# A change to a kernel

A Trainium2 kernel in Tile. Each change is traced through the code before it is run; then its result is given, and at the end why.

## The inputs

From the reference program:

~~~python
D_MODEL = 1024
BATCH = 1
SEQ = 256
DEPTH = 2
D_FF = 2816
HEAD_DIM = 64
N_Q_HEADS = 16
N_KV_HEADS = 2
Q_PER_KV = N_Q_HEADS // N_KV_HEADS
ATTN_WIDTH = N_Q_HEADS * HEAD_DIM
KV_WIDTH = N_KV_HEADS * HEAD_DIM
WINDOW = 128
ATTN_BLOCK = 128
SGU_CHUNK = 128
SGU_GROUPS = 8
SGU_GROUP_CH = 128
SGU_WIDTH = SGU_GROUPS * SGU_GROUP_CH
IN_SPLIT_SIZES = (ATTN_WIDTH, KV_WIDTH, KV_WIDTH, SGU_WIDTH, SGU_WIDTH, D_MODEL, D_MODEL)
IN_WIDTH = sum(IN_SPLIT_SIZES)
IN_SPLIT_POINTS = tuple(int(p) for p in np.cumsum(IN_SPLIT_SIZES)[:-1])
RMS_EPS = 1e-6
LN_EPS = 1e-5
MASK_VALUE = -1e30
kernel_name = "hybrid_swa_sink_gmlp_macaron_sandwich"
_drawn_inputs = setup_inputs
def setup_inputs(seed: int = 0) -> dict:
    key = jax.random.key(seed)
    ks = iter(jax.random.split(key, 32))
    f32 = jnp.float32
    def nrm(shape, fan_in, scale=1.0):
        return jax.random.normal(next(ks), shape, f32) * (scale * fan_in ** -0.5)
    def gain(shape):
        return 1.0 + 0.05 * jax.random.normal(next(ks), shape, f32)
    L, D = DEPTH, D_MODEL
    return {
        "x": jax.random.normal(next(ks), (BATCH, SEQ, D), f32),
        "ffn1_pre_g": gain((L, D)),
        "ffn1_w1": nrm((L, D, 2 * D_FF), D),
        "ffn1_w2": nrm((L, D_FF, D), D_FF),
        "ffn1_post_g": gain((L, D)),
        "mix_pre_g": gain((L, D)),
        "w_in": nrm((L, D, IN_WIDTH), D),
        "attn_sinks": 0.5 * jax.random.normal(next(ks), (L, N_Q_HEADS), f32),
        "sgu_ln_g": gain((L, SGU_WIDTH)),
        "sgu_ln_b": 0.02 * jax.random.normal(next(ks), (L, SGU_WIDTH), f32),
        "sgu_w": nrm((L, SGU_GROUPS, SGU_CHUNK, SGU_CHUNK), SGU_CHUNK, 0.5),
        "sgu_b": gain((L, SGU_GROUPS, SGU_CHUNK)),
        "w_attn_branch": nrm((L, ATTN_WIDTH, D), ATTN_WIDTH),
        "w_sgu_branch": nrm((L, SGU_WIDTH, D), SGU_WIDTH),
        "w_out": nrm((L, D, D), D),
        "mix_post_g": gain((L, D)),
        "ffn2_pre_g": gain((L, D)),
        "ffn2_w1": nrm((L, D, 2 * D_FF), D),
        "ffn2_w2": nrm((L, D_FF, D), D_FF),
        "ffn2_post_g": gain((L, D)),
    }
def setup_inputs(seed=0):
    import zlib
    import numpy as np
    out = dict(_drawn_inputs(seed))
    spreads = {}
    factors = {'attn_sinks': 4.665, 'sgu_ln_g': 3.855, 'sgu_ln_b': 8.0}
    for name, (base, spread) in spreads.items():
        noise = np.random.default_rng([zlib.crc32(name.encode()), seed]).standard_normal(out[name].shape)
        drawn = base * np.exp(spread * noise) if base else spread * noise
        out[name] = __import__('jax').numpy.asarray(drawn.astype(out[name].dtype))
    for name, factor in factors.items():
        out[name] = (out[name] * factor).astype(out[name].dtype)
    return out
~~~

## The kernel

This version passes the check below. Parts that the changes do not touch are left out, as marked.

~~~python
from contextlib import ExitStack
import concourse.bass as bass
import concourse.tile as tile
from concourse import mybir
from concourse._compat import with_exitstack
from concourse.masks import make_identity
F32 = mybir.dt.float32
F32R = mybir.dt.float32r
I32 = mybir.dt.int32
AF = mybir.ActivationFunctionType
ALU = mybir.AluOpType
PSUM = bass.MemoryType.PSUM
P = 128
D = 1024
KD = D // P
S = 256
NT = S // P
F = 2816
FC = F // P
FA = 4
DEPTH = 2
NH = 16
NKV = 2
HD = 64
G = 8
RMS_EPS = 1e-6
LN_EPS = 1e-5
MASK = -1e30
RING = 9
RAW = 4
STAG = 4
AHEAD = 7
HOLD = 4
LEAD = (9, 7, 5, 2)
LEAD_MIX = (6, 5, 4, 2)
AMONG = {1: "m8", 3: "n8"}
TURN = 1
TURN1 = 1
CUT = 128
WARM = (11, 8)
ATTEND = (14, 17, 20, 24, 27, 29)
GATING = (8, 10, 8, 11)
@with_exitstack
def trunk(ctx: ExitStack, tc: tile.TileContext, a: dict, out: bass.AP):
    nc = tc.nc
    def pool(name, bufs, **kw):
        return ctx.enter_context(tc.tile_pool(name=name, bufs=bufs, **kw))
    const = pool("const", 1)
    rawp = pool("raw", RAW)
    ring = pool("ring", RING)
    xtp = pool("xt", 1)
    m8 = pool("m8", 6)
    n8 = pool("n8", 2)
    t4 = pool("t4", 2)
    t2 = pool("t2", 6)
    kvp = pool("kv", 1)
    gp = pool("gp", 2)
# ... lines 58 to 63 left out
    def new(p, shape, tag, dt=F32, **kw):
        ids[0] += 1
        return p.tile(shape, dt, tag=tag, name=f"{tag}_{ids[0]}", **kw)
    def f(ap):
        return ap.bitcast(F32)
    def flat(ap):
        return ap.rearrange("p a b -> p (a b)")
    class Stream:
        def __init__(self):
            self.src, self.where = [], []
            self.raw, self.split = {}, {}
            self.loaded = self.ready = 0
            self.free = RING
        def add(self, src, where="ring"):
            self.src.append(src)
            self.where.append(where)
            return len(self.src) - 1
        def load(self, n):
            while self.loaded < min(n, len(self.src)):
                u = self.loaded
                self.raw[u] = new(rawp, [P, 1024], "raw")
                nc.sync.dma_start(self.raw[u], self.src[u])
                self.loaded += 1
        def upto(self, n, spare=0):
            while self.ready < min(n, len(self.src)):
                u = self.ready
                if self.where[u] == "ring":
                    if self.free <= spare:
                        return
                    self.free -= 1
                self.load(u + 1)
                if self.where[u] == "ring":
                    h, lo = new(ring, [P, 1024], "wh", F32R), new(ring, [P, 1024], "wl", F32R)
                else:
                    at = self.where[u]
                    both = new({"m8": m8, "n8": n8}[at], [P, 2, 1024], at, F32R)
                    h, lo = both[:, 0, :], both[:, 1, :]
                raw = self.raw.pop(u)
                nc.scalar.copy(h, raw)
                nc.vector.tensor_tensor(out=lo, in0=raw, in1=f(h), op=ALU.subtract)
                self.split[u] = (h, lo)
                self.ready += 1
                self.load(u + 1 + RAW)
        def __getitem__(self, u):
            self.upto(u + 1)
            return self.split[u]
        def done(self, u):
            self.free += self.where[u] == "ring"
    st = Stream()
    def split(h, lo, src):
        nc.scalar.copy(h, src)
        nc.vector.tensor_tensor(out=lo, in0=src, in1=f(h), op=ALU.subtract)
    def halves():
        return [slice(h * 512, (h + 1) * 512) for h in range(2)]
    def square(parts, h, src):
        junk = new(t2, [P, 512], "t2")
        nc.scalar.activation(junk, src, AF.Square, accum_out=parts[:, h:h + 1])
    def rsqrt(sums):
        ys, ws = [], []
        for v, k in sums:
            y = new(tiny, [P, 1], "ry")
            nc.vector.tensor_scalar(out=y.bitcast(I32), in0=v.bitcast(I32), scalar1=-0.5,
                                    scalar2=float(0x5F3759DF + (k << 23)), op0=ALU.mult, op1=ALU.add)
            ys.append(y)
        for v, k in sums:
            w = new(tiny, [P, 1], "rw")
            nc.vector.tensor_scalar(out=w, in0=v, scalar1=-0.5 / 4.0 ** k, scalar2=None, op0=ALU.mult)
            ws.append(w)
        for _ in range(3):
            ts = []
            for y, w in zip(ys, ws):
                t = new(tiny, [P, 1], "rt")
                nc.vector.scalar_tensor_tensor(out=t, in0=y, scalar=w, in1=y, op0=ALU.mult, op1=ALU.mult)
                ts.append(t)
            for i, t in enumerate(ts):
                y = new(tiny, [P, 1], "ry")
                nc.vector.scalar_tensor_tensor(out=y, in0=t, scalar=1.5, in1=ys[i], op0=ALU.add, op1=ALU.mult)
                ys[i] = y
        return ys
    def total(parts):
        v = new(tiny, [P, 1], "rv")
        nc.vector.scalar_tensor_tensor(out=v, in0=parts[:, 0:1], scalar=D * RMS_EPS, in1=parts[:, 1:2],
                                       op0=ALU.add, op1=ALU.add)
        return v
    def bank():
        return new(mm, [P, 512], "mm")
    def transpose4(src, c0):
        ps = bank().rearrange("p (a b) -> p a b", a=4)
        for k in range(4):
            nc.tensor.transpose(ps[:, k, :], src[:, (c0 + k) * P:(c0 + k + 1) * P], ident)
        return ps
    def rows_of(t):
        return slice(t * P, (t + 1) * P)
    def gain(name, l):
        g = new(gp, [P, D], "gain")
        nc.sync.dma_start(g, a[name][l:l + 1, :].partition_broadcast(P))
        return g
    def diagonal(rs):
        n = len(rs)
        dg = new(t2, [P, n, P], "t2")
        for i, r in enumerate(rs):
            nc.vector.tensor_scalar(out=dg[:, i, :], in0=ident, scalar1=r, scalar2=None, op0=ALU.mult)
        return dg
    def spread(dg):
        n = dg.shape[1]
        ps = bank()[:, 0:n * P]
        nc.tensor.matmul(ps, ones, flat(dg), start=True, stop=True)
        rb = new(t2, [P, n, P], "t2")
        nc.scalar.copy(flat(rb), ps)
        return rb
    def bc4(ap):
        return ap.unsqueeze(1).to_broadcast([P, 4, P])
    def passes(o, sh, sl, wh, wl, which, start, stop):
        every = ((sh, wh), (sh, wl), (sl, wh))
        for i in which:
            nc.tensor.matmul(o, every[i][0], every[i][1], start=start and i == 0, stop=stop and i == 2)
    def feature_major(o, u, ah, al):
        wh, wl = st[u]
        for k in range(KD):
            ks = slice(k * P, (k + 1) * P)
            nc.tensor.matmul(o, wh[:, ks], ah[:, k, :], start=(k == 0), stop=False)
            nc.tensor.matmul(o, wh[:, ks], al[:, k, :], start=False, stop=False)
            nc.tensor.matmul(o, wl[:, ks], ah[:, k, :], start=False, stop=(k == KD - 1))
        st.done(u)
    def feature_pair(o, u, both):
        wh, wl = st[u]
        wide = [(o, wh, flat(both[:, k]), k) for k in range(KD)]
        narrow = [(o[:, 0:S], wl, both[:, k, 0, :], k) for k in range(KD)]
        todo = wide[:-1] + narrow + wide[-1:]
        for i, (out_, w, x, k) in enumerate(todo):
            nc.tensor.matmul(out_, w[:, k * P:(k + 1) * P], x, start=(i == 0), stop=(i == len(todo) - 1))
        st.done(u)
    class FirstFFN:
        def __init__(self, l, i, early=()):
            self.units = list(early)
            for u in range(len(early), 8):
                self.units.append(st.add(a[f"ffn{i}_w1"][l, u], "m8" if u < HOLD else "ring"))
            self.o = [None, None]
        def begin(self, t):
            self.o[t] = [bank(), bank()]
        def steps(self, t, xth, xtl):
            def one(half, k, which=(0, 1, 2)):
                h, lo = st[self.units[half * 4 + k // 2]]
                ws = slice(k % 2 * 512, (k % 2 + 1) * 512)
                passes(self.o[t][half], xth[:, k, rows_of(t)], xtl[:, k, rows_of(t)], h[:, ws], lo[:, ws],
                       which, k == 0, k == KD - 1)
                if t == 1 and k % 2 and 2 in which:
                    st.done(self.units[half * 4 + k // 2])
            hi = [lambda k=k: one(0, k, (0, 1)) for k in range(4)]
            lo = [lambda k=k: one(0, k, (2,)) for k in range(4)]
            rest = [lambda h=h, k=k: one(h, k, (0, 1, 2)) for h in range(2) for k in range(4 * (1 - h), KD)]
            return hi, lo, rest, one
# ... lines 216 to 226 left out
            def turn():
                split(hts[0][0][:, 0:FA, rows_of(t)], hts[0][1][:, 0:FA, rows_of(t)], transpose4(hh, 0))
            return turn
    class FirstMix:
        def __init__(self, l):
            self.units = [st.add(a["w_in"][l, u], "m8" if u < HOLD else "ring") for u in range(10)]
            self.o = [None, None]
            self.kv = [None, None]
        def begin(self, t):
            self.o[t] = [bank(), bank()]
        def steps(self, t, xth, xtl):
            def one(k, which):
                h, lo = st[self.units[k]]
                for i in which:
                    for o, b in zip(self.o[t], halves()):
                        passes(o, xth[:, k, rows_of(t)], xtl[:, k, rows_of(t)], h[:, b], lo[:, b],
                               (i,), k == 0, k == KD - 1)
                if t == 1 and 2 in which:
                    st.done(self.units[k])
            def two(k):
                if k == 0:
                    self.kv[t] = bank()
                h, lo = st[self.units[8 + k // 4]]
                ws = slice(k % 4 * 256, (k % 4 + 1) * 256)
                passes(self.kv[t][:, 0:256], xth[:, k, rows_of(t)], xtl[:, k, rows_of(t)], h[:, ws], lo[:, ws],
                       (0, 1, 2), k == 0, k == KD - 1)
                if t == 1 and k % 4 == 3:
                    st.done(self.units[8 + k // 4])
            hi = [lambda k=k: one(k, (0, 1)) for k in range(4)]
            lo = [lambda k=k: one(k, (2,)) for k in range(4)]
            rest = [lambda k=k: one(k, (0, 1, 2)) for k in range(4, KD)] + [lambda k=k: two(k) for k in range(KD)]
            return hi, lo, rest
        late = 6
        def finish(self, t, r, kv):
            vs, vv, kth, ktl, lng, lnb = kv
            sc = 1.0 if r is None else r
            o2 = self.kv[t]
            kd = new(t2, [P, NKV, 2, HD], "t2")
            ksrc = o2[:, P:2 * P].rearrange("p (g d) -> p g d", g=NKV)
            for i in range(2):
                nc.vector.tensor_scalar(out=kd[:, :, i, :], in0=ksrc, scalar1=sc, scalar2=None, op0=ALU.mult)
            for o, b in zip(self.o[t], halves()):
                nc.scalar.activation(vs[:, t, b], o, AF.Gelu, scale=sc)
            vsrc = o2[:, 0:P].rearrange("p (g d) -> p g d", g=NKV)
            nc.scalar.activation(vv[:, t, :, 0, :], vsrc, AF.Copy, scale=sc)
            nc.vector.scalar_tensor_tensor(out=vv[:, t, :, 1, :], in0=vsrc, scalar=sc,
                                           in1=f(vv[:, t, :, 0, :]), op0=ALU.mult, op1=ALU.subtract)
            def turn():
                kp = bank()[:, 0:NKV * P].rearrange("p (a b) -> p a b", a=NKV)
                for g in range(NKV):
                    nc.tensor.transpose(kp[:, g, :], kd[:, g, :, :].rearrange("p r d -> p (r d)"), ident)
                nc.scalar.copy(kth[:, :, rows_of(t)], kp)
                for r in range(2):
                    b = slice(r * HD, (r + 1) * HD)
                    nc.vector.tensor_tensor(out=ktl[r][b, :, rows_of(t)], in0=kp[b], in1=f(kth[b, :, rows_of(t)]),
                                            op=ALU.subtract)
                sums = new(tiny2, [P, 2, 6], "st")
                for h in range(2):
                    nc.vector.bn_stats(sums[:, h, :], vs[:, t, h * 512:(h + 1) * 512])
                mv = new(tiny2, [P, 2], "mv")
                nc.vector.bn_aggr(mv, sums.rearrange("p a b -> p (a b)"))
                ve = new(tiny, [P, 1], "rv")
                nc.vector.tensor_scalar(out=ve, in0=mv[:, 1:2], scalar1=LN_EPS, scalar2=None, op0=ALU.add)
                rs, = rsqrt([(ve, 0)])
                nc.vector.tensor_scalar(out=vs[:, t, :], in0=vs[:, t, :], scalar1=mv[:, 0:1], scalar2=rs,
                                        op0=ALU.subtract, op1=ALU.mult)
                nc.gpsimd.tensor_tensor(out=vs[:, t, :], in0=vs[:, t, :], in1=lng, op=ALU.mult)
                nc.gpsimd.tensor_tensor(out=vs[:, t, :], in0=vs[:, t, :], in1=lnb, op=ALU.add)
            return turn
    def project(units, lhs, k_post, gpost, gpre, nxt, xt):
        n = len(units)
        n0 = n - STAG
        o = [[bank(), bank()] for _ in range(NT)]
        def one(t, c, h, b):
            lh, ll = lhs(c)
            wh, wl = st[units[c]]
            passes(o[t][h], lh[:, rows_of(t)], ll[:, rows_of(t)], wh[:, b], wl[:, b], (0, 1, 2), c == 0, c == n - 1)
        end = units[-1] + 1
        fence = end if nxt is None else nxt.first.units[-1] + 1
        lead = LEAD if n > KD else LEAD_MIX
        for c in range(n0):
            for t in range(NT):
                for h, b in enumerate(halves()):
                    one(t, c, h, b)
            st.done(units[c])
            left = n0 - 1 - c
            st.upto(min(end + lead[left], fence) if left < len(lead) else min(units[c] + AHEAD + 1, end))
        parts = [new(tiny2, [P, 2], "parts") for _ in range(NT)]
        og = [new(t4, [P, D], "t4") for _ in range(NT)]
        def measure(t, h):
            square(parts[t], h, o[t][h])
        def weigh_o(t, h):
            b = halves()[h]
            nc.vector.tensor_tensor(out=og[t][:, b], in0=o[t][h], in1=gpost[:, b], op=ALU.mult)
        def add(t, h, r):
            b = halves()[h]
            nc.vector.scalar_tensor_tensor(out=xs[t][:, b], in0=og[t][:, b], scalar=r, in1=xs[t][:, b],
                                           op0=ALU.mult, op1=ALU.add)
        def weigh_x(t, h):
            b = halves()[h]
            nc.vector.tensor_tensor(out=og[t][:, b], in0=xs[t][:, b], in1=gpre[:, b], op=ALU.mult)
        def scale(t, r):
            for b in halves():
                nc.vector.tensor_scalar(out=og[t][:, b], in0=og[t][:, b], scalar1=r, scalar2=None, op0=ALU.mult)
        def head(t, between=None):
            for h in range(2):
                for c in range(n0, n):
                    if h == 1 and c == n - TURN and between:
                        between()
                    one(t, c, h, halves()[h])
                    if t == h == 1:
                        st.done(units[c])
                measure(t, h)
                if h == 0:
                    weigh_o(t, 0)
        if nxt is None:
            root = new(tiny, [P, 1], "rb")
            nc.scalar.activation(root, ones[:, 0:1], AF.Sqrt)
            head(0)
            c = new(t2, [P, 512], "t2")
            nc.scalar.copy(c, o[0][1])
            nc.gpsimd.tensor_tensor(out=og[0][:, 512:D], in0=c, in1=gpost[:, 512:D], op=ALU.mult)
# ... lines 349 to 384 left out
        xth, xtl = xt
        first = nxt.first
        def turn(t, h):
            return transpose4(og[t], h * 4)
        def quarter(t, h):
            return og[t].rearrange("p (a b) -> p a b", a=KD)[:, h * 4:h * 4 + 4, :]
        def high(t, h, ps):
            nc.scalar.copy(xth[:, h * 4:h * 4 + 4, rows_of(t)], ps)
        def low(t, h, ps):
            at = (slice(None), slice(h * 4, h * 4 + 4), rows_of(t))
            nc.vector.tensor_tensor(out=xtl[at], in0=ps, in1=f(xth[at]), op=ALU.subtract)
# ... lines 396 to 403 left out
        def turn00():
            ps[0] = turn(0, 0)
            high(0, 0, ps[0])
# ... lines 407 to 409 left out
        hi, lo, rest = first.steps(0, xth, xtl)[:3]
# ... lines 411 to 446 left out
        hi, lo, rest = first.steps(1, xth, xtl)[:3]
# ... lines 448 to 460 left out
    class FFN:
        def __init__(self, l, i, early=()):
            self.l, self.i = l, i
            w1, w2 = a[f"ffn{i}_w1"][l], a[f"ffn{i}_w2"][l]
            self.first = FirstFFN(l, i, early)
            n = 2 * (FC - FA)
            self.cols = [st.add(w1[8 + u]) for u in range(n)]
            self.rows = [st.add(w2[u]) for u in range(FC)]
            self.into = None
            self.pre, self.post, self.k_post = f"ffn{i}_pre_g", f"ffn{i}_post_g", 4
        def prepare(self):
            self.into = [(new(m8, [P, 8, S], "m8", F32R), new(m8, [P, 8, S], "m8", F32R))]
        def lhs(self, c):
            return self.into[c // 8][0][:, c % 8, :], self.into[c // 8][1][:, c % 8, :]
        def middle(self, xt, xth, xtl, turn1, early):
            for _ in range(2):
                self.into.append((new(m8, [P, 8, S], "m8", F32R), new(m8, [P, 8, S], "m8", F32R)))
            for c in range(FA, FC):
                o = [bank(), bank()]
                us = self.cols[(c - FA) * 2:(c - FA) * 2 + 2]
                for half in range(2):
                    feature_pair(o[half], us[half], xt)
                if c == FA + 2:
                    turn1()
                s = new(t2, [P, 512], "t2")
                y = s.rearrange("p (a b) -> p a b", a=2)
                for half in range(2):
                    nc.scalar.copy(y[:, half, :], o[half][:, S:2 * S])
                    nc.vector.tensor_tensor(out=y[:, half, :], in0=o[half][:, 0:S], in1=y[:, half, :], op=ALU.add)
                    if half == 0:
                        nc.scalar.activation(y[:, 0, :], y[:, 0, :], AF.Silu)
                nc.vector.tensor_tensor(out=y[:, 1, :], in0=y[:, 0, :], in1=y[:, 1, :], op=ALU.mult)
                st.upto(us[1] + 1 + AHEAD)
                hh, hl = self.lhs(c)
                split(hh, hl, s[:, S:2 * S])
                if c == FA + 2:
                    early()
    class Mix:
        def __init__(self, l):
# ... lines 500 to 503 left out
            self.q = [st.add(w[10 + j]) for j in range(KD)]
            self.gb = [st.add(w[34 + j]) for j in range(KD)]
            self.sg = [st.add(a["w_sgu_branch"][l, j]) for j in range(KD)]
            self.ga = [st.add(w[26 + j]) for j in range(KD)]
            self.at = [st.add(a["w_attn_branch"][l, j]) for j in range(KD)]
            self.rows, self.among = [], []
            for j in range(KD):
                self.rows.append(st.add(a["w_out"][l, j]))
                if j in AMONG:
                    self.among.append(st.add(a["ffn2_w1"][l, len(self.among)], AMONG[j]))
            self.into = None
            self.pre, self.post, self.k_post = "mix_pre_g", "mix_post_g", 5
        def tables(self):
            l = self.l
            self.wt = new(lay, [P, G, P], "wt")
            nc.sync.dma_start(self.wt, a["sgu_w"][:, l])
            nc.gpsimd.affine_select(out=self.wt, in_=self.wt, compare_op=ALU.is_ge, fill=0.0, base=0,
                                    pattern=[[0, G], [1, P]], channel_multiplier=-1)
            self.sb = new(lay, [P, G, P], "sb")
            nc.sync.dma_start(self.sb, a["sgu_b"][l:l + 1].partition_broadcast(P))
        def prepare(self):
            vs = new(n8, [P, NT, D], "n8")
            vv = new(kvp, [P, NT, NKV, 2, HD], "vv", F32R)
            kth = new(kvp, [P, NKV, S], "kth", F32R)
            self.into = (vs, vv, kth, ktl, gain("sgu_ln_g", self.l), gain("sgu_ln_b", self.l))
        def lhs(self, c):
            return self.mh[:, c, :], self.ml[:, c, :]
        def gating(self, g):
            vs = self.into[0]
            ps = bank().rearrange("p (a b c) -> p a b c", a=2, b=NT)
            for i in range(2):
                for n in range(NT):
                    nc.tensor.matmul(ps[:, i, n, :], vs[:, n, (g + i) * P:(g + i + 1) * P], self.wt[:, g + i, :],
                                     start=True, stop=True)
            y = new(t2, [P, 2, NT, P], "t2")
            nc.vector.tensor_tensor(out=y, in0=ps, in1=self.sb[:, g:g + 2, :].unsqueeze(2).to_broadcast([P, 2, NT, P]),
                                    op=ALU.add)
            yf = y.rearrange("p a n t -> p a (n t)")
            nc.vector.tensor_tensor(out=yf, in0=yf, in1=self.ut[:, g:g + 2, :], op=ALU.mult)
            split(self.ysh[:, g:g + 2, :], self.ysl[:, g:g + 2, :], yf)
        def attend(self, g, n, heads):
            _, vv, kth, ktl = self.into[:4]
            l, qs_, yah, yal = self.l, self.qs, self.yah, self.yal
            nh = len(heads)
            order = heads[0::2] + heads[1::2]
            nk = (n + 1) * P
            qs = rows_of(n)
            half = nh // 2
            s = [bank().rearrange("p (a b) -> p a b", a=half) for _ in range(2)]
            for i in range(half):
                for r in range(2):
                    q_ = qs_[r][:, heads[0] // 2 + i, qs]
                    nc.tensor.matmul(s[r][:, i, :], q_, kth[:, g, 0:nk], start=True, stop=False)
                    nc.tensor.matmul(s[r][:, i, :], q_, ktl[r][:, g, 0:nk], start=False, stop=True)
            yield 2
            m = new(tiny2, [P, 8], "m")
            p = new(t4, [P, nh, nk], "t4")
            mk = mask.rearrange("p a b -> p (a b)")[:, 256 - nk:]
            for i, hd in enumerate(order):
                nc.vector.tensor_tensor_reduce(out=p[:, i, :], in0=s[i // half][:, i % half, :], in1=mk, scale=1.0,
                                               scalar=sinks[:, l, hd:hd + 1], op0=ALU.add, op1=ALU.max,
                                               accum_out=m[:, i:i + 1])
            nm = new(tiny2, [P, 8], "nm")
            nc.vector.tensor_scalar(out=nm[:, :nh], in0=m[:, :nh], scalar1=-1.0, scalar2=None, op0=ALU.mult)
            sk = new(tiny2, [P, 8], "sk")
            nc.vector.tensor_tensor(
                out=sk[:, :nh].rearrange("p (r j) -> p r j", r=2),
                in0=sinks[:, l, heads[0]:heads[0] + nh].rearrange("p (j r) -> p r j", r=2),
                in1=nm[:, :nh].rearrange("p (r j) -> p r j", r=2), op=ALU.add)
            sm = new(tiny2, [P, 8], "sm")
            for i in range(nh):
                nc.scalar.activation(p[:, i, :], p[:, i, :], AF.Exp, bias=nm[:, i:i + 1],
                                     accum_out=sm[:, i:i + 1])
            nc.scalar.activation(sk[:, :nh], sk[:, :nh], AF.Exp)
            yield 2
            dn = new(tiny2, [P, 8], "dn")
            nc.vector.tensor_tensor(out=dn[:, :nh], in0=sm[:, :nh], in1=sk[:, :nh], op=ALU.add)
            rd = new(tiny2, [P, 8], "rd")
            nc.vector.reciprocal(rd[:, :nh], dn[:, :nh])
            nc.gpsimd.tensor_tensor(out=p, in0=p, in1=rd[:, :nh].unsqueeze(2).to_broadcast([P, nh, nk]),
                                    op=ALU.mult)
            yield 3
            parts = []
            for i0 in range(0, half, 2):
                four = (i0, i0 + 1, half + i0, half + i0 + 1)
                for c in range(n + 1):
                    ps = bank()
                    for i, hd in enumerate(four):
                        nc.tensor.transpose(ps[:, i * P:(i + 1) * P], p[:, hd, c * P:(c + 1) * P], ident)
                    ph, pl = new(t2, [P, 512], "t2", F32R), new(t2, [P, 512], "t2", F32R)
                    split(ph, pl, ps)
                    parts.append((i0, c, ph, pl))
            yield 2
            outs = []
            for i0, c, ph, pl in parts:
                if c == 0:
                    o = bank()
                    outs.append((i0, o))
                v = vv[:, c, g].rearrange("p r d -> p (r d)")
                nc.tensor.matmul(o, v, ph, start=(c == 0), stop=False)
                nc.tensor.matmul(o, v, pl, start=False, stop=(c == n))
            yield 1
            for i0, o in outs:
                o = o.rearrange("p (a b) -> p a b", a=4)
                y0, y = new(t2, [P, 2, P], "t2"), new(t2, [P, 2, P], "t2")
                parity = [(slice(r * HD, (r + 1) * HD), slice((1 - r) * HD, (2 - r) * HD), slice(2 * r, 2 * r + 2))
                          for r in range(2)]
                for own, other, rs in parity:
                    nc.scalar.copy(y0[own], o[other, rs, :])
                for own, other, rs in parity:
                    nc.vector.tensor_tensor(out=y[own], in0=o[own, rs, :], in1=y0[own], op=ALU.add)
                js = slice(heads[0] // 2 + i0, heads[0] // 2 + i0 + 2)
                split(yah[:, js, qs], yal[:, js, qs], y)
        def middle(self, xt, xth, xtl, turn1, early):
            todo = {}
            now = [0]
            def at(slot, fn):
                todo.setdefault(slot, []).append(fn)
            def pairs(units, ah, al, evac):
                for j in range(KD):
                    for fn in todo.pop((now[0], 0), ()):
                        fn()
                    if j % 2 == 0:
                        o = bank().rearrange("p (a b) -> p a b", a=2)
                    feature_major(o[:, j % 2, :], units[j], ah, al)
                    for fn in todo.pop((now[0], 1), ()):
                        fn()
                    if units is self.at:
                        st.upto(self.rows[-1] + 1, 1)
                    else:
                        st.upto(units[j] + 1 + AHEAD)
                    if j % 2:
                        at((now[0] + 1, 1), lambda j=j, o=o: evac(j - 1, o))
                    now[0] += 1
            def drain():
                for k in sorted(todo):
                    for fn in todo.pop(k):
                        fn()
            self.ut = new(n8, [P, G, S], "n8")
            at((4, 0), turn1)
            at((5, 1), early)
            self.ysh, self.ysl = new(m8, [P, G, S], "m8", F32R), new(m8, [P, G, S], "m8", F32R)
            for i, slot in enumerate(GATING):
                at((slot, 0), lambda i=i: self.gating(2 * i))
            pairs(self.u, xth, xtl, lambda j, o: nc.scalar.activation(self.ut[:, j:j + 2, :], o, AF.Gelu))
            self.qs = new(m8, [P, KD, S], "m8", F32R), new(m8, [P, KD, S], "m8", F32R)
            self.yah, self.yal = new(m8, [P, KD, S], "m8", F32R), new(m8, [P, KD, S], "m8", F32R)
            def evac_q(j, o):
                js = slice(j, j + 2)
                own = [(self.qs[r], slice(r * HD, (r + 1) * HD), slice((1 - r) * HD, (2 - r) * HD)) for r in range(2)]
                for q, b, _ in own:
                    nc.scalar.mul(q[b, js, :], o[b], 0.125)
                for q, b, other in own:
                    nc.vector.scalar_tensor_tensor(out=q[other, js, :], in0=o[b], scalar=0.125,
                                                   in1=f(q[b, js, :]), op0=ALU.mult, op1=ALU.subtract)
            calls = []
            for g in range(NKV):
                h0 = g * 8
                calls.append((g, 0, list(range(h0, h0 + 8))))
                for i0 in range(0, 8, 4):
                    calls.append((g, 1, list(range(h0 + i0, h0 + i0 + 4))))
            def go(gen):
                wait = next(gen, None)
                if wait is not None:
                    at((now[0] + wait, 0), lambda: go(gen))
            for slot, call in zip(ATTEND, calls):
                at((slot, 0), lambda call=call: go(self.attend(*call)))
            pairs(self.q, xth, xtl, evac_q)
            gb = new(n8, [P, KD, S], "n8")
            pairs(self.gb, xth, xtl, lambda j, o: nc.scalar.copy(gb[:, j:j + 2, :], o))
            so = new(n8, [P, KD, S], "n8")
            pairs(self.sg, self.ysh, self.ysl, lambda j, o: nc.scalar.copy(so[:, j:j + 2, :], o))
            ga = new(m8, [P, KD, S], "m8")
            pairs(self.ga, xth, xtl, lambda j, o: nc.scalar.copy(ga[:, j:j + 2, :], o))
            def gates():
                for gt in (gb, ga):
                    for h in range(2):
                        hs = slice(h * 4, h * 4 + 4)
                        nc.scalar.activation(gt[:, hs, :], gt[:, hs, :], AF.Sigmoid)
                        if gt is gb:
                            nc.gpsimd.tensor_tensor(out=so[:, hs, :], in0=so[:, hs, :], in1=gb[:, hs, :],
                                                    op=ALU.mult)
            at((now[0], 1), gates)
            self.mh, self.ml = new(m8, [P, KD, S], "m8", F32R), new(m8, [P, KD, S], "m8", F32R)
            def merge(j, o):
                js = slice(j, j + 2)
                y = new(t2, [P, 2, S], "t2")
                nc.vector.tensor_tensor(out=y, in0=o, in1=ga[:, js, :], op=ALU.mult)
                nc.gpsimd.tensor_tensor(out=y, in0=y, in1=so[:, js, :], op=ALU.add)
                split(self.mh[:, js, :], self.ml[:, js, :], y)
            pairs(self.at, self.yah, self.yal, merge)
            drain()
    subs = []
    for l in range(DEPTH):
        subs += [FFN(l, 1), Mix(l)]
        subs.append(FFN(l, 2, subs[-1].among))
    ident = new(const, [P, P], "ident")
    make_identity(nc, ident)
# ... lines 702 to 711 left out
    ones = new(const, [P, P], "ones")
    nc.gpsimd.memset(ones, 1.0)
    mask = new(const, [P, 2, P], "mask")
    nc.gpsimd.memset(mask, 0.0)
    nc.gpsimd.affine_select(out=mask[:, 0, :], in_=mask[:, 0, :], compare_op=ALU.is_gt, fill=MASK,
                            base=0, pattern=[[1, P]], channel_multiplier=-1)
    nc.gpsimd.affine_select(out=mask[:, 1, :], in_=mask[:, 1, :], compare_op=ALU.is_ge, fill=MASK,
                            base=0, pattern=[[-1, P]], channel_multiplier=1)
    ktl = [new(const, [P, NKV, S], f"ktl{r}", F32R) for r in range(2)]
    for k in ktl:
        nc.gpsimd.memset(f(k), 0.0)
    first = subs[0].first
    xu = new(n8, [P, KD, S], "n8", F32R), new(n8, [P, KD, S], "n8", F32R)
    xg = [new(t4, [P, KD, P], "t4") for _ in range(NT)]
    def quarter0(t, h):
        return slice(None), slice(h * 4, h * 4 + 4), rows_of(t)
    def weigh(t, h, ps):
        ks = slice(h * 4, h * 4 + 4)
        nc.vector.tensor_tensor(out=xg[t][:, ks, :], in0=ps, in1=g0[:, ks].unsqueeze(2).to_broadcast([P, 4, P]),
                                op=ALU.mult)
    def high0(x, t, h):
        nc.scalar.copy(x[0][quarter0(t, h)], xg[t][:, h * 4:h * 4 + 4, :])
    def low0(x, t, h):
        nc.vector.tensor_tensor(out=x[1][quarter0(t, h)], in0=xg[t][:, h * 4:h * 4 + 4, :],
                                in1=f(x[0][quarter0(t, h)]), op=ALU.subtract)
    one = []
    for t in range(NT):
        first.begin(t)
        one.append(first.steps(t, *xu)[3])
    def units(u, tiles=range(NT)):
        for t in tiles:
            for k in range(2):
                one[t](u // 4, u % 4 * 2 + k)
    def part(u, t, which):
        for k in range(2):
            one[t](u // 4, u % 4 * 2 + k, which)
    def warm(n):
        for _ in range(n):
            nc.tensor.transpose(cold[:, 0:P], ident, ident)
# ... lines 751 to 789 left out
    st.upto(6)
    units(3)
    st.upto(8)
    units(4)
    rb = spread(dg)
    both = new(xtp, [P, KD, 2, S], "xt", F32R)
    xt = both[:, :, 0, :], both[:, :, 1, :]
    for t in range(NT):
        for h in range(2):
            ks = slice(h * 4, h * 4 + 4)
            nc.vector.tensor_tensor(out=xg[t][:, ks, :], in0=xg[t][:, ks, :], in1=bc4(rb[:, t, :]), op=ALU.mult)
            high0(xt, t, h)
            low0(xt, t, h)
        st.upto(9 + t)
        units(5 + t)
    units(7)
    st.upto(8 + AHEAD)
    subs[0].prepare()
    turns = [first.finish(t, r01[t], subs[0].into) for t in range(NT)]
    def turn1():
        for turn in turns:
            turn()
    for i, sub in enumerate(subs):
        last = i == len(subs) - 1
        nxt = None if last else subs[i + 1]
        gains = []
        def early():
            gains.append(gain(sub.post, i // 3))
            if not last:
                gains.append(gain(nxt.pre, (i + 1) // 3))
            if i == 0:
                nc.sync.dma_start(sinks, a["attn_sinks"].unsqueeze(0).partition_broadcast(P))
            if isinstance(nxt, Mix):
                nxt.tables()
        sub.middle(both, *xt, turn1, early)
        turn1 = project(sub.rows, sub.lhs, sub.k_post, gains[0], None if last else gains[1], nxt, xt)
def kernel(**inputs):
    import numpy as np
    import concourse.bacc as bacc
    from concourse.bass_utils import run_bass_kernel_spmd
    L = DEPTH
    src = {k: np.asarray(v) for k, v in inputs.items()}
    def cols(w):
        n = w.shape[2] // P
        return w.reshape(L, KD, P, n, P).transpose(0, 3, 2, 1, 4).reshape(L, n, P, KD * P)
    def rows(w, k):
        n = w.shape[2]
        m = w.shape[1] // P // k
        return w.reshape(L, m, k, P, n).transpose(0, 1, 3, 2, 4).reshape(L, m, P, k * n)
    arrays = {"x": src["x"].reshape(S, D)}
    for i in (1, 2):
        w1 = src[f"ffn{i}_w1"]
        g, u = w1[:, :, :F], w1[:, :, F:]
        na = FA * P
        b = np.stack([cols(g[:, :, na:]), cols(u[:, :, na:])], axis=2)
        arrays[f"ffn{i}_w1"] = np.concatenate(
            [rows(g[:, :, :na], 2), rows(u[:, :, :na], 2), b.reshape(L, -1, P, KD * P)], axis=1)
        arrays[f"ffn{i}_w2"] = src[f"ffn{i}_w2"].reshape(L, FC, P, D)
        for s in ("pre_g", "post_g"):
            arrays[f"ffn{i}_{s}"] = src[f"ffn{i}_{s}"]
    q, k, v, u, vs, ga, gb = np.split(src["w_in"], np.cumsum([1024, 128, 128, 1024, 1024, 1024]), axis=2)
    arrays["w_in"] = np.concatenate(
        [rows(vs, 1), rows(np.concatenate([v, k], axis=2), 4), cols(q), cols(u), cols(ga), cols(gb)], axis=1)
    arrays["w_attn_branch"] = cols(src["w_attn_branch"])
    arrays["w_sgu_branch"] = cols(src["w_sgu_branch"])
    arrays["w_out"] = rows(src["w_out"], 1)
    arrays["mix_pre_g"], arrays["mix_post_g"] = src["mix_pre_g"], src["mix_post_g"]
    arrays["attn_sinks"] = src["attn_sinks"]
    for s in ("sgu_ln_g", "sgu_ln_b"):
        arrays[s] = src[s]
    arrays["gain0"] = src["ffn1_pre_g"][0].reshape(KD, P).T
    arrays["sgu_w"] = src["sgu_w"].transpose(3, 0, 1, 2)
    arrays["sgu_b"] = src["sgu_b"]
    arrays = {f"in_{n}": np.ascontiguousarray(x) for n, x in arrays.items()}
    nc = bacc.Bacc("TRN2", target_bir_lowering=False, num_devices=1, dynamic_dma_scratch_size=256)
    args = {n[3:]: nc.dram_tensor(n, x.shape, F32, kind="ExternalInput").ap() for n, x in arrays.items()}
    out = nc.dram_tensor("out", (S, D), F32, kind="ExternalOutput").ap()
    with tile.TileContext(nc) as tc:
        trunk(tc, args, out)
    r = run_bass_kernel_spmd(nc, [arrays], core_ids=[0])
    return r.results[0]["out"].reshape(1, S, D)
~~~

## The check

Each version is built for the chip and then run in the instruction-level simulator with its race detector on. The run must end, and the outputs must be finite and agree with the reference within bounds. A version can fail by a data race, a semaphore race, a deadlock, NaN or inf, wrong values, a read of memory that it has not written, or a refusal by the build. The simulator fills memory that was never written with NaN and refuses most reads of bytes that still belong to an earlier tile. Tile gives a tile its slot at its first write; tiles of one tag take their slots in the order in which the code first writes them, while other ready work may be reordered; a deadlock over slots is found when the kernel is built.

## Change 1, to the kernel above

~~~diff
--- before.py
+++ after.py
@@ -32,14 +32,14 @@
 AHEAD = 7
 HOLD = 4
 LEAD = (9, 7, 5, 2)
-LEAD_MIX = (6, 5, 4, 2)
+LEAD_MIX = (6, 5, 4, 3)
 AMONG = {1: "m8", 3: "n8"}
 TURN = 1
 TURN1 = 1
 CUT = 128
 WARM = (11, 8)
-ATTEND = (14, 17, 20, 24, 27, 29)
-GATING = (8, 10, 8, 11)
+ATTEND = (13, 16, 19, 22, 25, 28)
+GATING = (9, 10, 11, 12)
 @with_exitstack
 def trunk(ctx: ExitStack, tc: tile.TileContext, a: dict, out: bass.AP):
     nc = tc.nc
@@ -74,6 +74,7 @@
             self.raw, self.split = {}, {}
             self.loaded = self.ready = 0
             self.free = RING
+            self.rest = None
         def add(self, src, where="ring"):
             self.src.append(src)
             self.where.append(where)
@@ -98,14 +99,22 @@
                     at = self.where[u]
                     both = new({"m8": m8, "n8": n8}[at], [P, 2, 1024], at, F32R)
                     h, lo = both[:, 0, :], both[:, 1, :]
-                raw = self.raw.pop(u)
-                nc.scalar.copy(h, raw)
-                nc.vector.tensor_tensor(out=lo, in0=raw, in1=f(h), op=ALU.subtract)
+                nc.scalar.copy(h, self.raw[u])
                 self.split[u] = (h, lo)
                 self.ready += 1
+                self.low()
+                self.rest = u
+        def low(self):
+            if self.rest is not None:
+                u = self.rest
+                self.rest = None
+                h, lo = self.split[u]
+                nc.vector.tensor_tensor(out=lo, in0=self.raw.pop(u), in1=f(h), op=ALU.subtract)
                 self.load(u + 1 + RAW)
         def __getitem__(self, u):
             self.upto(u + 1)
+            if self.rest == u:
+                self.low()
             return self.split[u]
         def done(self, u):
             self.free += self.where[u] == "ring"
@@ -288,12 +297,12 @@
                 ve = new(tiny, [P, 1], "rv")
                 nc.vector.tensor_scalar(out=ve, in0=mv[:, 1:2], scalar1=LN_EPS, scalar2=None, op0=ALU.add)
                 rs, = rsqrt([(ve, 0)])
-                nc.vector.tensor_scalar(out=vs[:, t, :], in0=vs[:, t, :], scalar1=mv[:, 0:1], scalar2=rs,
-                                        op0=ALU.subtract, op1=ALU.mult)
-                nc.gpsimd.tensor_tensor(out=vs[:, t, :], in0=vs[:, t, :], in1=lng, op=ALU.mult)
-                nc.gpsimd.tensor_tensor(out=vs[:, t, :], in0=vs[:, t, :], in1=lnb, op=ALU.add)
+                nc.vector.scalar_tensor_tensor(out=vs[:, t, :], in0=vs[:, t, :], scalar=mv[:, 0:1], in1=lng,
+                                               op0=ALU.subtract, op1=ALU.mult)
+                nc.vector.scalar_tensor_tensor(out=vs[:, t, :], in0=vs[:, t, :], scalar=rs, in1=lnb,
+                                               op0=ALU.mult, op1=ALU.add)
             return turn
-    def project(units, lhs, k_post, gpost, gpre, nxt, xt):
+    def project(units, lhs, k_post, gpost, gpre, nxt, xt, behind=None):
         n = len(units)
         n0 = n - STAG
         o = [[bank(), bank()] for _ in range(NT)]
@@ -305,10 +314,14 @@
         fence = end if nxt is None else nxt.first.units[-1] + 1
         lead = LEAD if n > KD else LEAD_MIX
         for c in range(n0):
+            if behind:
+                behind(c, 0)
             for t in range(NT):
                 for h, b in enumerate(halves()):
                     one(t, c, h, b)
             st.done(units[c])
+            if behind:
+                behind(c, 1)
             left = n0 - 1 - c
             st.upto(min(end + lead[left], fence) if left < len(lead) else min(units[c] + AHEAD + 1, end))
         parts = [new(tiny2, [P, 2], "parts") for _ in range(NT)]
@@ -535,12 +548,17 @@
                 for n in range(NT):
                     nc.tensor.matmul(ps[:, i, n, :], vs[:, n, (g + i) * P:(g + i + 1) * P], self.wt[:, g + i, :],
                                      start=True, stop=True)
+            yield 1
             y = new(t2, [P, 2, NT, P], "t2")
             nc.vector.tensor_tensor(out=y, in0=ps, in1=self.sb[:, g:g + 2, :].unsqueeze(2).to_broadcast([P, 2, NT, P]),
                                     op=ALU.add)
             yf = y.rearrange("p a n t -> p a (n t)")
             nc.vector.tensor_tensor(out=yf, in0=yf, in1=self.ut[:, g:g + 2, :], op=ALU.mult)
-            split(self.ysh[:, g:g + 2, :], self.ysl[:, g:g + 2, :], yf)
+            yield 1
+            nc.scalar.copy(self.ysh[:, g:g + 2, :], yf)
+            yield 1
+            nc.vector.tensor_tensor(out=self.ysl[:, g:g + 2, :], in0=yf, in1=f(self.ysh[:, g:g + 2, :]),
+                                    op=ALU.subtract)
         def attend(self, g, n, heads):
             _, vv, kth, ktl = self.into[:4]
             l, qs_, yah, yal = self.l, self.qs, self.yah, self.yal
@@ -555,7 +573,7 @@
                     q_ = qs_[r][:, heads[0] // 2 + i, qs]
                     nc.tensor.matmul(s[r][:, i, :], q_, kth[:, g, 0:nk], start=True, stop=False)
                     nc.tensor.matmul(s[r][:, i, :], q_, ktl[r][:, g, 0:nk], start=False, stop=True)
-            yield 2
+            yield 3
             m = new(tiny2, [P, 8], "m")
             p = new(t4, [P, nh, nk], "t4")
             mk = mask.rearrange("p a b -> p (a b)")[:, 256 - nk:]
@@ -570,55 +588,64 @@
                 out=sk[:, :nh].rearrange("p (r j) -> p r j", r=2),
                 in0=sinks[:, l, heads[0]:heads[0] + nh].rearrange("p (j r) -> p r j", r=2),
                 in1=nm[:, :nh].rearrange("p (r j) -> p r j", r=2), op=ALU.add)
+            yield 1
             sm = new(tiny2, [P, 8], "sm")
             for i in range(nh):
                 nc.scalar.activation(p[:, i, :], p[:, i, :], AF.Exp, bias=nm[:, i:i + 1],
                                      accum_out=sm[:, i:i + 1])
             nc.scalar.activation(sk[:, :nh], sk[:, :nh], AF.Exp)
-            yield 2
+            yield 3
             dn = new(tiny2, [P, 8], "dn")
             nc.vector.tensor_tensor(out=dn[:, :nh], in0=sm[:, :nh], in1=sk[:, :nh], op=ALU.add)
             rd = new(tiny2, [P, 8], "rd")
             nc.vector.reciprocal(rd[:, :nh], dn[:, :nh])
             nc.gpsimd.tensor_tensor(out=p, in0=p, in1=rd[:, :nh].unsqueeze(2).to_broadcast([P, nh, nk]),
                                     op=ALU.mult)
-            yield 3
+            yield 4
             parts = []
-            for i0 in range(0, half, 2):
-                four = (i0, i0 + 1, half + i0, half + i0 + 1)
+            for i0 in range(0, nh, 4):
                 for c in range(n + 1):
                     ps = bank()
-                    for i, hd in enumerate(four):
+                    for i, hd in enumerate(range(i0, i0 + 4)):
                         nc.tensor.transpose(ps[:, i * P:(i + 1) * P], p[:, hd, c * P:(c + 1) * P], ident)
                     ph, pl = new(t2, [P, 512], "t2", F32R), new(t2, [P, 512], "t2", F32R)
                     split(ph, pl, ps)
                     parts.append((i0, c, ph, pl))
-            yield 2
+            yield 5
             outs = []
             for i0, c, ph, pl in parts:
                 if c == 0:
                     o = bank()
-                    outs.append((i0, o))
+                    outs.append((i0, o.rearrange("p (a b) -> p a b", a=4)))
                 v = vv[:, c, g].rearrange("p r d -> p (r d)")
                 nc.tensor.matmul(o, v, ph, start=(c == 0), stop=False)
                 nc.tensor.matmul(o, v, pl, start=False, stop=(c == n))
+            yield 2
+            y0, y = [new(t2, [P, half, P], "t2") for _ in range(2)]
+            sides = []
+            for r in range(2):
+                i0, o = outs[r % len(outs)]
+                at = r * half - i0
+                sides.append((slice(r * HD, (r + 1) * HD), slice((1 - r) * HD, (2 - r) * HD), o[:, at:at + half, :]))
+            for own, other, o in sides:
+                nc.scalar.copy(y0[own], o[other])
             yield 1
-            for i0, o in outs:
-                o = o.rearrange("p (a b) -> p a b", a=4)
-                y0, y = new(t2, [P, 2, P], "t2"), new(t2, [P, 2, P], "t2")
-                parity = [(slice(r * HD, (r + 1) * HD), slice((1 - r) * HD, (2 - r) * HD), slice(2 * r, 2 * r + 2))
-                          for r in range(2)]
-                for own, other, rs in parity:
-                    nc.scalar.copy(y0[own], o[other, rs, :])
-                for own, other, rs in parity:
-                    nc.vector.tensor_tensor(out=y[own], in0=o[own, rs, :], in1=y0[own], op=ALU.add)
-                js = slice(heads[0] // 2 + i0, heads[0] // 2 + i0 + 2)
-                split(yah[:, js, qs], yal[:, js, qs], y)
+            for own, other, o in sides:
+                nc.vector.tensor_tensor(out=y[own], in0=o[own], in1=y0[own], op=ALU.add)
+            yield 1
+            js = slice(heads[0] // 2, heads[0] // 2 + half)
+            nc.scalar.copy(yah[:, js, qs], y)
+            yield 1
+            nc.vector.tensor_tensor(out=yal[:, js, qs], in0=y, in1=f(yah[:, js, qs]), op=ALU.subtract)
         def middle(self, xt, xth, xtl, turn1, early):
             todo = {}
             now = [0]
             def at(slot, fn):
                 todo.setdefault(slot, []).append(fn)
+            def go(gen, half):
+                wait = next(gen, None)
+                if wait is not None:
+                    at(divmod(half + wait, 2), lambda: go(gen, half + wait))
             def pairs(units, ah, al, evac):
                 for j in range(KD):
                     for fn in todo.pop((now[0], 0), ()):
@@ -633,19 +660,19 @@
                     else:
                         st.upto(units[j] + 1 + AHEAD)
                     if j % 2:
-                        at((now[0] + 1, 1), lambda j=j, o=o: evac(j - 1, o))
+                        half = 2 * now[0] + 3
+                        at(divmod(half, 2), lambda j=j, o=o, half=half: go(evac(j - 1, o), half))
                     now[0] += 1
-            def drain():
-                for k in sorted(todo):
-                    for fn in todo.pop(k):
-                        fn()
             self.ut = new(n8, [P, G, S], "n8")
             at((4, 0), turn1)
             at((5, 1), early)
             self.ysh, self.ysl = new(m8, [P, G, S], "m8", F32R), new(m8, [P, G, S], "m8", F32R)
             for i, slot in enumerate(GATING):
-                at((slot, 0), lambda i=i: self.gating(2 * i))
-            pairs(self.u, xth, xtl, lambda j, o: nc.scalar.activation(self.ut[:, j:j + 2, :], o, AF.Gelu))
+                at((slot, 0), lambda i=i, slot=slot: go(self.gating(2 * i), 2 * slot))
+            def to(dst, j, o, func=AF.Copy):
+                nc.scalar.activation(dst[:, j:j + 2, :], o, func)
+                yield from ()
+            pairs(self.u, xth, xtl, lambda j, o: to(self.ut, j, o, AF.Gelu))
             self.qs = new(m8, [P, KD, S], "m8", F32R), new(m8, [P, KD, S], "m8", F32R)
             self.yah, self.yal = new(m8, [P, KD, S], "m8", F32R), new(m8, [P, KD, S], "m8", F32R)
             def evac_q(j, o):
@@ -653,6 +680,7 @@
                 own = [(self.qs[r], slice(r * HD, (r + 1) * HD), slice((1 - r) * HD, (2 - r) * HD)) for r in range(2)]
                 for q, b, _ in own:
                     nc.scalar.mul(q[b, js, :], o[b], 0.125)
+                yield 1
                 for q, b, other in own:
                     nc.vector.scalar_tensor_tensor(out=q[other, js, :], in0=o[b], scalar=0.125,
                                                    in1=f(q[b, js, :]), op0=ALU.mult, op1=ALU.subtract)
@@ -662,19 +690,15 @@
                 calls.append((g, 0, list(range(h0, h0 + 8))))
                 for i0 in range(0, 8, 4):
                     calls.append((g, 1, list(range(h0 + i0, h0 + i0 + 4))))
-            def go(gen):
-                wait = next(gen, None)
-                if wait is not None:
-                    at((now[0] + wait, 0), lambda: go(gen))
             for slot, call in zip(ATTEND, calls):
-                at((slot, 0), lambda call=call: go(self.attend(*call)))
+                at((slot, 0), lambda slot=slot, call=call: go(self.attend(*call), 2 * slot))
             pairs(self.q, xth, xtl, evac_q)
             gb = new(n8, [P, KD, S], "n8")
-            pairs(self.gb, xth, xtl, lambda j, o: nc.scalar.copy(gb[:, j:j + 2, :], o))
+            pairs(self.gb, xth, xtl, lambda j, o: to(gb, j, o))
             so = new(n8, [P, KD, S], "n8")
-            pairs(self.sg, self.ysh, self.ysl, lambda j, o: nc.scalar.copy(so[:, j:j + 2, :], o))
+            pairs(self.sg, self.ysh, self.ysl, lambda j, o: to(so, j, o))
             ga = new(m8, [P, KD, S], "m8")
-            pairs(self.ga, xth, xtl, lambda j, o: nc.scalar.copy(ga[:, j:j + 2, :], o))
+            pairs(self.ga, xth, xtl, lambda j, o: to(ga, j, o))
             def gates():
                 for gt in (gb, ga):
                     for h in range(2):
@@ -690,9 +714,15 @@
                 y = new(t2, [P, 2, S], "t2")
                 nc.vector.tensor_tensor(out=y, in0=o, in1=ga[:, js, :], op=ALU.mult)
                 nc.gpsimd.tensor_tensor(out=y, in0=y, in1=so[:, js, :], op=ALU.add)
-                split(self.mh[:, js, :], self.ml[:, js, :], y)
+                yield 2
+                nc.scalar.copy(self.mh[:, js, :], y)
+                yield 1
+                nc.vector.tensor_tensor(out=self.ml[:, js, :], in0=y, in1=f(self.mh[:, js, :]), op=ALU.subtract)
             pairs(self.at, self.yah, self.yal, merge)
-            drain()
+            def behind(c, part):
+                for fn in todo.pop((now[0] + c, part), ()):
+                    fn()
+            return behind
     subs = []
     for l in range(DEPTH):
         subs += [FFN(l, 1), Mix(l)]
@@ -821,8 +851,8 @@
                 nc.sync.dma_start(sinks, a["attn_sinks"].unsqueeze(0).partition_broadcast(P))
             if isinstance(nxt, Mix):
                 nxt.tables()
-        sub.middle(both, *xt, turn1, early)
-        turn1 = project(sub.rows, sub.lhs, sub.k_post, gains[0], None if last else gains[1], nxt, xt)
+        behind = sub.middle(both, *xt, turn1, early)
+        turn1 = project(sub.rows, sub.lhs, sub.k_post, gains[0], None if last else gains[1], nxt, xt, behind)
 def kernel(**inputs):
     import numpy as np
     import concourse.bacc as bacc
~~~

### Trace

1. The hunks in order.
 - Constants: `LEAD_MIX`, `ATTEND` to (13, 16, 19, 22, 25, 28), `GATING` to (9, 10, 11, 12).
 - `Stream`: the low half of a split unit is deferred through `rest` and `low()`; tags raw, wh, wl, m8, n8.
 - `FirstMix.finish`: the SGU layer norm becomes two Vector `scalar_tensor_tensor` on `vs`.
 - `project`: calls `behind(c, 0)` and `behind(c, 1)` in the `n0` loop.
 - `gating`: becomes a generator in four parts; one mm bank, one t2 tile, `ysh`, `ysl`.
 - `attend`: waits now count half slots; parts grouped by four in `order`; one `y0`, `y` pair per call.
 - `middle`: `go` carries `half`, evacuations become generators, `drain` is replaced by a returned `behind`.
 - `evac_q`: a `yield 1` between the high and low writes of `qs`.
 - `merge`: yields between sum, high and low.
 - Main loop: passes `behind`.

2. `Stream`. Unit u: `nc.scalar.copy(h, self.raw[u])`, then `self.low()` finishes unit u-1, then `self.rest = u`. Can a consumer read `lo` before it is written? `__getitem__` has `if self.rest == u: self.low()`, and any earlier unit was finished when the next one was split. Raw slots: `low()` pops u's raw and then loads through unit u+4, so u+1..u+4 are live, which is 4 = `RAW`. Unit u+5 is not requested before u+1's low. This closes.

3. Layer norm. Old: ((vs - mean) * rs) * g + b. New: (vs - mean) * g, then * rs + b. This is the same value up to rounding. `lng`, `lnb` and `vs` are SBUF tiles on all 128 partitions, so both SBUF inputs start in the same quadrant. Both scalars are [P, 1] fp32. Legal.

4. Slot clock. `pairs` runs six times over 8 slots: u 0-7, q 8-15, gb 16-23, sg 24-31, ga 32-39, at 40-47. Each slot pops `(now[0], 0)` before its matmuls and `(now[0], 1)` after. `behind` covers slots 48..51, since n = 8 and `n0` = 4. The last `merge` starts at half 2*47+3 = 97, continues at 99 and ends at 100 = (50, 0). It writes columns 6 and 7, read only in `head` after slot 51. The merge for columns 4 and 5 runs at 93, 95 and 96 = (48, 0), also before `head`. No callback is lost. An FFN `middle` returns None and `if behind:` skips.

5. `gating`. Starts at halves 18, 20, 22, 24 and ends at 21, 23, 25, 27. It reads `ut`, whose last evacuation is at half 2*7+3 = 17. It reads `vs` after `turn1` at (4, 0). `ysh`, `ysl` are first read at slot 24. This closes.

6. `evac_q` against the first `attend`. Evacuation is queued at odd j with `half = 2 * now[0] + 3`.
 - j=1: now 9, half 21 = (10, 1); low part at 22 = (11, 0).
 - j=3: now 11, half 25 = (12, 1); low part at 26 = (13, 0).
 - j=7: now 15, half 33 = (16, 1); low part at 34 = (17, 0).
 
 The first call is `(g=0, n=0, heads 0..7)` in slot 13, that is key (13, 0). Its first part reads `q_ = qs_[r][:, heads[0] // 2 + i, qs]` for i = 0..3, all 128 partitions. Columns 2 and 3 are those of the j=3 evacuation. Which callback in list (13, 0) runs first?

7. The `for slot, call in zip(ATTEND, calls)` loop appends the attend lambda before `pairs(self.q, ...)` begins. The low part of `evac_q` is appended by `go` while (12, 1) is being popped. `at` does `todo.setdefault(slot, []).append(fn)`, and `divmod(26, 2)` is the same key (13, 0). In the list attend therefore stands before evac_q low, and `for fn in todo.pop(...)` runs attend first.

8. What has been written at that moment? The high part wrote `q[b, js, :]`: for r = 0 partitions 0-63 and for r = 1 partitions 64-127, columns 2 and 3. `q[other, js, :]`, the opposite 64 partitions of each `qs` tile, is written only by the `scalar_tensor_tensor` that comes after the attend matmuls in the code. The matmul with i = 2, r = 0 reads partitions 64-127 of `qs[0][:, 2, 0:128]`, and no earlier instruction under that name writes them. Tile derives dependencies from code order, so the later write becomes a write after the read, not a producer. Reordering cannot rescue it: the write must wait for the read.

9. What do those bytes hold? `qs` takes m8 slots at its first write in (10, 1). m8 has 6 slots. The previous FFN's `into` filled six m8 tiles, and `FirstMix` put four streamed units there, so the bytes still belong to an earlier tile. The simulator refuses such a read. In the old code `evac_q` finished wholly in (12, 1) and the first attend was in slot 14, so the collision is new.

10. Other attends. Call 2 at half 32 reads columns 0 and 1, complete by half 22; call 3 at half 38 reads columns 2 and 3, complete at 26. Call 4 at half 44 reads columns 4..7, whose last low part is at 34. Those close. Each call spans 3+1+3+4+5+2+1+1+1 = 21 halves; the last ends at 56+21 = 77, before slot 40 reads `yah`.

11. Could a slot deadlock at build come earlier? With starts s spaced by 6:
 - t2 (6 slots): four part tiles live from s+11 to s+16, and `y0`, `y` from s+18 to s+21. The next call's parts begin at s+17, so the peak is 4+2 = 6. Gating's y tiles end by half 27, before the first parts at 37; merge's start at half 85, after 77.
 - t4 (2 slots): `p` is live from s+3 to s+11, the next from s+9, the one after from s+15. Peak 2.
 - m8: `ga` is first written at (34, 1), after `ysh`, `ysl` and `qs` are last read. Then `yah`, `yal`, `ga`, `mh`, `ml` and one `AMONG` unit make 6.
 - mm: two score banks, at most two output banks and two for `pairs` give about 6. The pool's size is in left-out lines, and the physical limit is 8 banks.
 
 No cycle appears.

12. Head grouping. For nh = 8, `outs` holds i0 = 0 (even heads) and 4 (odd heads), and `at = r*4 - i0` = 0 for both. For nh = 4 there is one entry and `at` = 0, 2. The indices match `order`, so no wrong values come from there. `gates` is appended to (40, 1) after `ga`'s last evacuation (half 81), so it runs after it.

13. `_init_` of Mix, part of `finish` and the tail of `project` are partly left out; nothing above rests on them.

14. Weighing: the only fault found is in steps 6-9, and it is certain on every schedule because code order fixes it. It is met in the first Mix layer, before any output exists. The forecast is a refused read of bytes in `qs` that still hold an earlier tile's data.

Verdict before the run: it reads memory that it has not written, or goes out of bounds (chance of passing: 4 in 100).

### Result

The version read memory that it had not written, or went out of bounds.

~~~text
RuntimeError: Attempt to read data for sbuf tensor m8_496_2559 (id: 432) accessed memory that's potentially conflicting with
  - m8_104_453 (line 66, id: 99)
~~~

## Trying a fix

Steps 6 to 9 found this. The message's reader tile m8_496_2559 (id 432) is likely one of the `qs` pair, read by attend in key (13, 0) before the low part of `evac_q`; m8_104_453 (id 99) is likely the earlier m8 owner of the unwritten half.

~~~diff
--- before.py
+++ after.py
@@ -692,5 +692,5 @@
                     calls.append((g, 1, list(range(h0 + i0, h0 + i0 + 4))))
             for slot, call in zip(ATTEND, calls):
-                at((slot, 0), lambda slot=slot, call=call: go(self.attend(*call), 2 * slot))
+                at((slot, 1), lambda slot=slot, call=call: go(self.attend(*call), 2 * slot + 1))
             pairs(self.q, xth, xtl, evac_q)
             gb = new(n8, [P, KD, S], "n8")
~~~

The first call moves from half 26 to 27, after the low part at 26 has completed columns 2 and 3. All six calls move together, so their spacing and the t2 and t4 peaks of 6 and 2 stay; the last ends at half 78, before slot 40. Two `pairs` banks may now be open beside two score and two output banks, 6 in all. The size of mm is unseen, so some risk remains, as does a second hidden fault. Chance of passing: 83 in 100.

The patched version passed the check.

The pass confirms that starting `attend` after the low part in (13, 0) is enough; the patched version was not run on a chip. The patch cures the read order. It gives up one half slot of the earlier start in all six calls, though only the first met the fault; moving that call alone to half 27 is the narrower place to mend. That the mm pool suffices rested on left-out lines; the build now bears it out.

## Why change 1 failed

Tile takes dependencies from code order, as the code and its stated behaviour show: a write that comes after a read waits for that read and cannot feed it. Before the change, both parts of `evac_q` ran in one callback, and the first `attend` started in slot 14, so every column it read was whole. A chip would be harmed too: the matmuls would take stale values (not run).

The trace in hindsight. Steps 6 to 9 decided it, and they hold. Recounted for the failing version: 21 halves per call, last end 77, first parts at 37, `ga` first written at (34, 1), last `merge` at 97, 99 and 100. In the patched version all six starts move by one half, so the first parts come at 38 and the last end is 78. Its pass settles, for the simulator and the build, the doubts closed in steps 2 to 5 and 10 to 12, since the other lines are kept and the spacing of the calls is the same. The mm count in step 11, "about 6", was an estimate over a pool size left out of the print; the pass shows that it builds. The trace's forecast did not rest on it.

To carry over. When a producer is split into deferred parts on a slot schedule, compute the half slot of its last part for each column and compare it with the first reader; on an equal key, check which callback was appended first.
